# A change to a kernel

A Trainium2 kernel in raw Bass. Each change is traced through the code before it is run; then its result is given, and at the end why.

## The inputs

From the reference program:

~~~python
D_MODEL = 1024
BATCH = 1
SEQ = 256
DEPTH = 2
CHUNK = 64
N_A_LAYERS = DEPTH // 2
N_B_LAYERS = DEPTH - N_A_LAYERS
SSM_EXPAND = 2
D_INNER = SSM_EXPAND * D_MODEL
SSM_HEAD_DIM = 64
SSM_HEADS = D_INNER // SSM_HEAD_DIM
SSM_GROUPS = 8
SSM_HEADS_PER_GROUP = SSM_HEADS // SSM_GROUPS
D_STATE = 128
D_CONV = 4
CONV_DIM = D_INNER + 2 * SSM_GROUPS * D_STATE
D_IN_PROJ = 2 * D_INNER + 2 * SSM_GROUPS * D_STATE + SSM_HEADS
DT_MIN = 1e-3
DT_MAX = 1e-1
SB_HEADS = 16
SB_HEAD_DIM = D_MODEL // SB_HEADS
SB_WIDTH = SB_HEADS * SB_HEAD_DIM
Q_BLOCK = 128
D_FF = 4 * D_MODEL
DEEPNORM_ALPHA = (2 * DEPTH) ** 0.25
DEEPNORM_BETA = (8 * DEPTH) ** -0.25
LN_EPS = 1e-5
RMS_EPS = 1e-5
DEPTH_2 = 1
H_A = 8
HD_A = 64
W_A = H_A * HD_A
MOBA_BLOCK = 256
MOBA_TOPK = 3
Q_CHUNK = 64
NUM_BUCKETS = 32
MAX_EXACT = NUM_BUCKETS // 2
MAX_DISTANCE = 128
H_B = 4
HD_B = 128
W_B = H_B * HD_B
CONV_K = 4
DN_CHUNK = 64
N_GROUPS = 4
EXPERTS_PER_GROUP = 8
TOPK_IN_GROUP = 2
D_FF_EXPERT = 256
def setup_inputs(seed=0):
    out = dict(first_inputs(seed))
    for name, value in second_inputs(seed + 1).items():
        if name != "x":
            out[name + "_2"] = value
    return out
def setup_inputs(seed=0):
    import zlib
    import numpy as np
    out = dict(_drawn_inputs(seed))
    spreads = {}
    factors = {'ssm_conv_b': 3.473,
     'rel_bias_2': 3.225,
     'final_norm_w_2': 7.716,
     'norm1_w_2': 8.0,
     'norm2_w_2': 5.204,
     'b_mod_2': 3.135,
     'onorm_w_2': 8.0,
     'b_rg_2': 8.0,
     'b_re_2': 45.626}
    for name, (base, spread) in spreads.items():
        noise = np.random.default_rng([zlib.crc32(name.encode()), seed]).standard_normal(out[name].shape)
        drawn = base * np.exp(spread * noise) if base else spread * noise
        out[name] = jnp.asarray(drawn.astype(out[name].dtype))
    for name, factor in factors.items():
        out[name] = (out[name] * factor).astype(out[name].dtype)
    return out
~~~

## The kernel

This version passes the check below. Parts that the changes do not touch are left out, as marked.

~~~python
from contextlib import ExitStack
import concourse.bass as bass
from concourse import mybir
F32 = mybir.dt.float32
F32R = mybir.dt.float32r
ACT = mybir.ActivationFunctionType
ALU = mybir.AluOpType
AX_X = mybir.AxisListType.X
P = 128
T = 256
TT = T // P
D = 1024
KD = D // P
ALPHA = 4.0 ** 0.25
# ... lines 15 to 29 left out
COUNTS = [("in", 24), ("out", 8), ("mod0", 4), ("mlp0", 32), ("mod1", 4), ("k", 4), ("q", 4), ("v", 4), ("o", 4),
          ("mod2", 4), ("mlp1", 32), ("mod3", 4), ("qa", 2), ("ka", 2), ("va", 2), ("conv2", 6), ("zb", 2), ("gate", 8),
          ("mod4", 4), ("up_a", 2), ("up_b", 2), ("wout2", 4), ("mod5", 4), ("moe", 96)]
FIRST = {}
_n = 0
for _name, _count in COUNTS:
    FIRST[_name] = _n
# ... lines 37 to 61 left out
def unit(first, p, i=0, per=0):
    u = first + p
    return u // RING + i * (per // RING), u % RING
def wait(eng, sem, value):
    if isinstance(value, int) and value <= 0:
        return
    eng.wait_ge(sem, value)
# ... lines 69 to 75 left out
def build(nc, x, weights, small, consts, levels, onehot, cols, rows, ln_rows, rms_rows, b_mod, rel_bias, out):
    with ExitStack() as ctx:
# ... lines 78 to 82 left out
        PS = ctx.enter_context(nc.psum_tensor("banks", [P, 8, 512], F32))
# ... lines 84 to 94 left out
        ln_row = at("ln_gain_bias", 128, [P, 2, D])
# ... lines 96 to 101 left out
        before = const[:, slice(*CONST["before"])]
# ... lines 103 to 105 left out
        stats = tiny[:, 0:24].rearrange("p (t c s) -> p t c s", t=2, c=2)
        mv = tiny[:, 24:28].rearrange("p (t s) -> p t s", t=2)
        veps, rstd, nmean = tiny[:, 28:30], tiny[:, 30:32], tiny[:, 32:34]
# ... lines 109 to 137 left out
        pre = at("pre_norm", 176, [P, TT, D])
# ... lines 139 to 146 left out
        mod = at("mod", 136, [P, 6, D])
# ... lines 148 to 150 left out
        hn = at("normed", 128, [P, TT, D])
# ... lines 152 to 192 left out
        mm_a = at("mix", 176, [P, TT, D])
# ... lines 194 to 218 left out
        S = Signals()
# ... lines 220 to 226 left out
        def _(sp):
            sp.dma_start(h[:, :, :], x.rearrange("(t p) d -> p t d", p=P)).then_inc(S["x_in"], 16)
            sp.dma_start(const[:, :], consts).then_inc(S["x_in"], 16)
# ... lines 230 to 249 left out
        def _(act):
            A = act.activation
            step = Steps(act, S["act_step"])
            def split(q, j):
# ... lines 254 to 256 left out
                wait(act, S["unit_done"], 4 * q + j - 3)
                A(hi[j][:, :], raw[j][:, :], ACT.Copy).then_inc(S["w_hi_done"], 1)
            def to_T(r, banks=4):
                for n in range(4):
                    act.wait_ge(S["tr_done"], 4 * r + n + 1)
                    A(hTh[:, 4 * (n % 2):4 * (n % 2) + 4, n // 2 * P:(n // 2 + 1) * P],
                      tr_bank(n, banks + n), ACT.Copy).then_inc(S["tr_hi"], 1)
            def softplus(n, ready, before=0):
                act.wait_ge(S[ready[0]], ready[1])
                step(A(st[:, 0:n], sx[:, 0:n], ACT.Abs))
                A(st[:, 0:n], st[:, 0:n], ACT.Exp, scale=-1.0).then_inc(S[ready[2]], 1)
                act.wait_ge(S[ready[2]], before + 1)
                A(sw[:, 0:n], st[:, 0:n], ACT.Ln, bias=1.0).then_inc(S[ready[2]], 1)
            to_T(0)
# ... lines 271 to 278 left out
            def conv(i, j, q):
                u0 = FIRST["in"] + j
                act.wait_ge(S["unit_done"], 4 * i + j + 1)
# ... lines 282 to 293 left out
            for i in range(4, 6):
                if i == 5:
                    step(A(rr["a_log"], rr["a_log"], ACT.Exp))
                    softplus(64, ("dt_read", 1, "dt_exp"))
                for j in range(RING):
                    n = 4 * i + j - 16
                    act.wait_ge(S["unit_done"], 4 * i + j + 1)
# ... lines 301 to 332 left out
            def layer_norm(r):
                for t in range(TT):
                    act.wait_ge(S["ln_norm_in"], TT * r + t + 1)
                    A(pre[:, t, :], pre[:, t, :], ACT.Identity, bias=nmean[:, t:t + 1], scale=rstd[:, t:t + 1]
                      ).then_inc(S["ln_norm"], 1)
            def mlp(m, first):
                def relu(j, q, s, i, n):
                    act.wait_ge(S["unit_done"], 4 * q + s + 1)
# ... lines 341 to 364 left out
            layer_norm(0)
            to_T(1, 0)
            plain_splits(FIRST["mod0"], 4)
            mlp(0, FIRST["mlp0"])
            layer_norm(1)
            to_T(2)
            plain_splits(FIRST["mod1"], 4)
            for n in range(8):
                q, j = unit(FIRST["k"], n)
                act.wait_ge(S["unit_done"], 4 * q + j + 1)
# ... lines 375 to 378 left out
            for c in range(2):
# ... lines 380 to 382 left out
                act.wait_ge(S["unit_done"], 4 * q + j + 1)
# ... lines 384 to 398 left out
                    act.wait_ge(S["sb_lw"], p)
                    A(wbuf[(p - 1) % 2][:, :, :], wbuf[(p - 1) % 2][:, :, :], ACT.Exp).then_inc(S["sb_w"], 1)
                if p >= 2:
                    o_high(p - 2)
            act.wait_ge(S["sb_lw"], SB_PAIRS)
            A(wbuf[1][:, :, :], wbuf[1][:, :, :], ACT.Exp).then_inc(S["sb_w"], 1)
            o_high(SB_PAIRS - 2)
            o_high(SB_PAIRS - 1)
            plain_splits(FIRST["o"], 4)
            layer_norm(2)
            to_T(3, 0)
            plain_splits(FIRST["mod2"], 4)
            mlp(1, FIRST["mlp1"])
            layer_norm(3)
# ... lines 413 to 419 stand in the diff
                        act.wait_ge(S["moe_done"], t + 1)
                    A(pre[:, t, :], h[:, t, :], ACT.Square, accum_out=ms8[:, t:t + 1]).then_inc(S["rms_sq"], 1)
            rms(0)
            to_T(4)
            plain_splits(FIRST["mod3"], 4)
# ... lines 425 to 431 stand in the diff
                A((qaT, kaT)[n // 2][:, 2 * (n % 2):2 * (n % 2) + 2, :],
                  PS[:, n, :].rearrange("p (c t) -> p c t", c=2), ACT.Copy, scale=(0.125, 1.0)[n // 2]
                  ).then_inc(S["qk_read"], 1)
                split(q + 1, j)
            plain_splits(FIRST["va"], 1)
            q, j = unit(FIRST["va"], 1)
            act.wait_ge(S["unit_done"], 4 * q + j + 1)
            for t in range(TT):
                A(va[:, t, :], PS[:, 4 + t, :], ACT.Copy).then_inc(S["v_read"], 1)
            split(q + 1, j)
            for n in range(6):
                q, j = unit(FIRST["conv2"], n)
                act.wait_ge(S["unit_done"], 4 * q + j + 1)
                for c in range(2):
# ... lines 446 to 453 left out
            act.wait_ge(S["unit_done"], 4 * q + j + 1)
# ... lines 455 to 457 left out
            for c in range(4):
                plain_splits(FIRST["gate"] + 2 * c, 1)
                q, j = unit(FIRST["gate"], 2 * c + 1)
                act.wait_ge(S["unit_done"], 4 * q + j + 1)
# ... lines 462 to 487 left out
            act.wait_ge(S["small_read"], 4 + 1)
# ... lines 489 to 512 left out
            to_T(5)
            plain_splits(FIRST["wout2"], 4)
            rms(1)
            to_T(6, 0)
# ... lines 517 to 524 left out
            def moe(nt):
# ... lines 526 to 529 left out
                def silu(q, s, e, n):
                    act.wait_ge(S["unit_done"], 4 * q + s + 1)
# ... lines 532 to 573 left out
            act.wait_ge(S["small_read"], 6 + 1)
# ... lines 575 to 581 left out
        def _(pe):
# ... lines 583 to 587 left out
            def unit_T(q, j, xT, outs):
                pe.wait_ge(S["w_lo_done"], 4 * q + j + 1)
                w = [t[:, :].rearrange("p (k f) -> p k f", k=KD) for t in (hi[j], lo[j])]
                for c in range(2):
                    for k in range(KD):
                        last = product(outs[c], [t[:, k, c * P:(c + 1) * P] for t in w],
                                       [f(k) for f in xT], k == 0, k == KD - 1)
                last.then_inc(S["unit_done"], 1)
            def unit_N(q, j, xT, k0, ks, outs, start, stop, nt=TT):
                pe.wait_ge(S["w_lo_done"], 4 * q + j + 1)
                w = [t[:, :].rearrange("p (k f) -> p k f", k=ks) for t in (hi[j], lo[j])]
                for t in range(nt):
                    for c in range(4 // ks):
                        for k in range(ks):
                            last = product(outs[c][t], [f(k0 + k)[:, t * P:(t + 1) * P] for f in xT],
# ... lines 603 to 613 stand in the diff
                    last.then_inc(S["tr_done"], 1)
                pe.wait_ge(S["tr_lo"], 4 * r + 4)
# ... lines 616 to 622 stand in the diff
                        last = product(outs[t], [f(k)[:, t * P:(t + 1) * P] for f in hT],
                                       [s[:, k, c0:c0 + n] for s in (wsh, wsl)], k == 0, k == KD - 1)
                return last
            def in_unit(q, j):
                unit_T(q, j, hT, [PS[:, j, c * T:(c + 1) * T] for c in range(2)])
            for j in range(RING):
                in_unit(0, j)
            with pe.Fori(1, 5) as i:
                for j in range(RING):
                    pe.wait_ge(S["conv_done"], 4 * i + j - 3)
                    in_unit(i, j)
            pe.wait_ge(S["small_lo_done"], 1)
            small_product([PS[:, 4, 0:32], PS[:, 4, 32:64]], 0, 32).then_inc(S["small_mm"], 1)
            for j in range(RING):
                pe.wait_ge(S["z_done"], j + 1)
# ... lines 638 to 645 left out
            pe.wait_ge(S["small_read"], 2)
# ... lines 647 to 716 left out
            def mod_units(k, bank):
                for n in range(4):
                    q, j = unit(FIRST[f"mod{k}"], n)
# ... lines 720 to 724 left out
                    last.then_inc(S["unit_done"], 1)
# ... lines 726 to 728 left out
            def mlp(m, first):
# ... lines 730 to 732 left out
                def down(q, s, n, start=False, stop=False):
                    unit_N(q, s, tiles(aTh[n % 2], aTl[n % 2]), 0, 2, outs, start, stop)
                def round_of(i, n, k):
                    for e in range(n, n + k):
                        if not (isinstance(i, int) and 4 * i + e < 4):
                            pe.wait_ge(S["relu_done"], CHUNKS * m + 4 * i + e - 3)
                        up(*unit(first, 2 * e - 1, i, 8), e)
                        if isinstance(i, int) and 4 * i + e == 1:
                            pe.wait_ge(S["mod_read"], 2 if m == 0 else 6)
                        pe.wait_ge(S["act_lo"], CHUNKS * m + 4 * i + e)
                        down(*unit(first, 2 * e, i, 8), e - 1, isinstance(i, int) and 4 * i + e == 1)
                up(*unit(first, 0), 0)
                round_of(0, 1, 4)
                with pe.Fori(1, 3) as i:
                    round_of(i, 1, 4)
# ... lines 748 to 758 stand in the diff
                    pe.wait_ge(S["mod_read"], 4)
                unit_T(*unit(FIRST["k"], n), hT, [PS[:, n % 4, c * T:(c + 1) * T] for c in range(2)])
            for n in range(4):
                unit_N(*unit(FIRST["v"], n), hT, 4 * (n % 2), 4,
                       [[PS[:, 4 + 2 * (n // 2) + t, :] for t in range(TT)]], n % 2 == 0, n % 2 == 1)
            def sb_scores(p):
                wait(pe, S["sb_zl"], p - 1)
                for c in range(2):
                    k, r, o = kT[64 * c:64 * c + 64, p, :], qT[64 * c:64 * c + 64, p, :], PS[:, 2 * (p % 2) + c, :]
                    mm(o[:, 0:T], k[:, 0:P], r, start=True, stop=True)
                    last = mm(o[:, T:T + P], k[:, P:T], r[:, P:T], start=True, stop=True)
                last.then_inc(S["sb_z"], 1)
            def sb_sums(p):
                pe.wait_ge(S["sb_mask"], p + 1)
                wait(pe, S["sb_lw"], p)
# ... lines 774 to 784 left out
                    mm(o, V[:, 0, n:n + 64], w[:, 0:T], start=True, stop=False)
                    last = mm(o[:, P:T], V[:, 1, n:n + 64], w[:, T:T + P], start=False, stop=True)
                last.then_inc(S["sb_o"], 1)
            pe.wait_ge(S["kq_read"], 8)
            pe.wait_ge(S["v_read"], 4)
            sb_scores(0)
            for p in range(SB_PAIRS):
                if p < SB_PAIRS - 1:
                    sb_scores(p + 1)
                sb_sums(p)
                if p >= 1:
                    sb_values(p - 1)
            sb_values(SB_PAIRS - 1)
            for n in range(4):
                pe.wait_ge(S["oT_lo_done"], 4 * (n % 2) + 4)
# ... lines 800 to 810 stand in the diff
            pe.wait_ge(S["pool_init"], 1 + 1)
            mm(PS[0:H_A, 7, 0:TABLE_W], relb[:, :], tabs[:, 0:TABLE_W], start=True, stop=True
               ).then_inc(S["small_mm"], 1)
            for n in range(4):
                unit_T(*unit(FIRST["qa"], n), hT, [PS[:, n, c * T:(c + 1) * T] for c in range(2)])
            for n in range(2):
                unit_N(*unit(FIRST["va"], n), hT, 4 * n, 4, [[PS[:, 4 + t, :] for t in range(TT)]], n == 0, n == 1)
            for n in range(6):
                pe.wait_ge(*(S["qk_read"], n + 1) if n < 4 else (S["conv_done"], 16 + n - 3))
                unit_T(*unit(FIRST["conv2"], n), hT, [PS[:, n % 4, c * T:(c + 1) * T] for c in range(2)])
            pe.wait_ge(S["small_read"], 2 + 1)
            pe.wait_ge(S["tab_sb"], 1)
            for n in range(2):
                unit_N(*unit(FIRST["zb"], n), hT, 4 * n, 4, [[PS[:, 6 + t, :] for t in range(TT)]], n == 0, n == 1)
# ... lines 825 to 882 left out
            pe.wait_ge(S["small_read"], 4 + 1)
# ... lines 884 to 937 left out
            pe.wait_ge(S["vn_sb"], 2)
            four(0, 0, lambda n: tile(4 + n, 1), lambda n: S1[:, n, :]).then_inc(S["ks_mm"], 1)
            four(1, 0, lambda n: tile(n, 1), lambda n: S1[:, n, :]).then_inc(S["ks_mm"], 1)
            four(3, 0, lambda n: PT[:, n, :], lambda n: vn0[:, n, :]).then_inc(S["o_mm"], 1)
            pe.wait_ge(S["r1_done"], 1)
            four(2, 1, lambda n: XiT[:, n, :], lambda n: R[:, n - 4, :]).then_inc(S["vn_mm"], 1)
            pe.wait_ge(S["vn_sb"], 3)
            four(4, 1, lambda n: PT[:, n, :], lambda n: R[:, n - 4, :]).then_inc(S["o_mm"], 1)
            pe.wait_ge(S["o_scaled"], 1)
            for t in range(TT):
                for n in range(H_B):
                    last = pe.transpose(tr_bank(0, 5 + t)[:, n, :], ob[:, t, n * P:(n + 1) * P], ident)
                last.then_inc(S["yb_tr"], 1)
            pe.wait_ge(S["yb_lo"], 2)
# ... lines 952 to 963 stand in the diff
            mm(PS[:, 2, 0:4], before, oh[:, 0, :], start=True, stop=True)
            mm(PS[:, 2, 4:8], ones, oh[:, 0, :], start=True, stop=False)
            mm(PS[:, 2, 4:8], before, oh[:, 1, :], start=False, stop=True)
            mm(PS[:, 2, 8:12], ones, oh[:, 0, :], start=True, stop=False)
            mm(PS[:, 2, 8:12], ones, oh[:, 1, :], start=False, stop=True).then_inc(S["small_mm"], 1)
            b = FIRST["moe"]
            def moe(nt):
                xT = tiles(hgh, hgl) if nt == 1 else hT
                outs = [[PS[:, 3 + (c if nt == 1 else 2 * c + t), :] for t in range(nt)] for c in range(2)]
                def gate_up(q, s, half, n):
                    unit_N(q, s, xT, 4 * half, 4, [[PS[:, n % 2 if nt == 1 else t, :] for t in range(nt)]],
                           half == 0, half == 1, nt)
                def transposes(e, n):
                    pe.wait_ge(S["gu_done"], nt * (e + 1))
# ... lines 978 to 987 left out
                def gather_group(g):
                    for half in range(2):
                        if half or not (isinstance(g, int) and g == 0):
                            pe.wait_ge(S["tr_lo"], 28 + 2 * g + half)
                        for c in range(4):
                            for t in range(TT):
                                d = (4 * half + c) * P
                                last = mm(tr_bank(0, 7)[:, c, :], hn[:, t, d:d + P],
# ... lines 996 to 1032 left out
                if nt == 1:
# ... lines 1034 to 1046 left out
                    pe.wait_ge(S["small_read"], 7 + 1)
# ... lines 1048 to 1054 left out
            pe.wait_ge(S["small_read"], 6 + 1)
# ... lines 1056 to 1061 left out
        def _(dve):
            tt, ts, stt = dve.tensor_tensor, dve.tensor_scalar, dve.scalar_tensor_tensor
# ... lines 1064 to 1069 left out
            def to_T(r, banks=4):
                for n in range(4):
                    dve.wait_ge(S["tr_hi"], 4 * r + n + 1)
                    a = (slice(None), slice(4 * (n % 2), 4 * (n % 2) + 4), slice(n // 2 * P, (n // 2 + 1) * P))
                    tt(hTl[a], tr_bank(n, banks + n), hTh[a].bitcast(F32), ALU.subtract).then_inc(S["tr_lo"], 1)
            def softplus(out, n, s, before=0):
                dve.wait_ge(s, before + 1)
                step(ts(su[:, 0:n], st[:, 0:n], 1.0, None, ALU.add))
                step(ts(sv[:, 0:n], su[:, 0:n], -1.0, None, ALU.add))
                step(tt(sv[:, 0:n], st[:, 0:n], sv[:, 0:n], ALU.subtract))
                step(dve.reciprocal(su[:, 0:n], su[:, 0:n]))
                step(tt(sv[:, 0:n], sv[:, 0:n], su[:, 0:n], ALU.mult))
                dve.wait_ge(s, before + 2)
                step(tt(sv[:, 0:n], sv[:, 0:n], sw[:, 0:n], ALU.add))
                step(stt(out, sx[:, 0:n], 0.0, sv[:, 0:n], ALU.max, ALU.add))
            to_T(0)
# ... lines 1086 to 1092 left out
            with dve.Fori(0, 4) as i:
                for j in range(RING):
                    dve.wait_ge(S["conv_first"], 8 * i + 2 * j + 2)
                    for c in range(2):
                        ct = 8 * i + 2 * j + c
                        for b in range(1, 4):
                            a = acc[j % 2][:, c, b:T]
                            last = stt(a, PS[:, j, c * T:(c + 1) * T - b], cc["conv_w"][:, bass.ds(4 * ct + 3 - b, 1)],
                                       a, ALU.mult, ALU.add)
# ... lines 1102 to 1109 left out
            tt(sx.rearrange("p (t n) -> p t n", t=TT), PS[:, 4, 0:64].rearrange("p (t n) -> p t n", t=TT),
               rr["dt_bias"].rearrange("p (o n) -> p o n", o=1).to_broadcast([P, TT, 32]), ALU.add
               ).then_inc(S["dt_read"], 1)
            softplus(dt_all, 64, S["dt_exp"])
            stt(da_all.rearrange("p (t n) -> p t n", t=TT), dt_all.rearrange("p (t n) -> p t n", t=TT), -1.0,
# ... lines 1115 to 1119 left out
            ts(ncs, PS[:, 5, 0:64], -1.0, None, ALU.mult).then_inc(S["small_read"], 1)
            dve.wait_ge(S["csT_done"], 1)
            tt(csT_lo[:, :], PS[0:32, 6, 0:T], csT_hi[:, :].bitcast(F32), ALU.subtract).then_inc(S["small_read"], 1)
# ... lines 1123 to 1130 left out
            def decay_arg(hp):
                dve.wait_ge(S["csb_done"], hp + 1)
                wait(dve, S["y_done"], hp - 2)
                for c in range(2):
                    n, o = 2 * hp + c, PS[:, 2 + hp % 2, c * T:(c + 1) * T]
                    stt(dec[hp % 3][:, c, 0:T], o, ncs[:, n:n + 1], mask_neg, ALU.add, ALU.add)
                    last = stt(dec[hp % 3][:, c, T:T + P], o[:, P:T], ncs[:, 32 + n:33 + n], mask_neg[:, 0:P],
                               ALU.add, ALU.add)
                last.then_inc(S["d_read"], 1)
            def skip(hp):
                dve.wait_ge(S["y_done"], hp + 1)
                wait(dve, S["yg_done"], hp - 1)
                stt(ysk[hp % 2][:, :], xbcT[:, hp, :], cc["skip"][:, hp:hp + 1], PS[:, 4 + hp % 2, 0:T], ALU.mult,
                    ALU.add).then_inc(S["y_read"], 1)
            def mean_square(g):
                dve.wait_ge(S["ms_done"], g + 1)
                ts(yrs[:, 2 * g:2 * g + 2], PS[:, 6 + g % 2, 0:2], 1.0 / 256, RMS_EPS, ALU.mult, ALU.add
                   ).then_inc(S["ms_read"], 1)
            def y_norm(g):
                dve.wait_ge(S["ms_wide"], g + 1)
                for c in range(2):
                    ct = 2 * g + c
                    stt(zT[:, ct, :], zT[:, ct, :], cc["norm_w"][:, ct:ct + 1], PS[:, 6 + g % 2, T:2 * T], ALU.mult,
# ... lines 1154 to 1170 left out
            y_norm(GROUPS - 3)
            y_low(GROUPS - 4)
            mean_square(GROUPS - 2)
            y_low(GROUPS - 3)
            y_norm(GROUPS - 2)
            mean_square(GROUPS - 1)
            y_low(GROUPS - 2)
            y_norm(GROUPS - 1)
            y_low(GROUPS - 1)
            def plain_splits(first, count):
                for p in range(count):
                    q, j = unit(first, p)
                    split(q + 1, j)
            def layer_norm(r, last_unit, banks):
                dve.wait_ge(S["unit_done"], last_unit)
# ... lines 1186 to 1193 stand in the diff
                    dve.wait_ge(S["ln_rstd"], TT * r + t + 1)
# ... lines 1195 to 1203 stand in the diff
                    tt(sbuf[n % 2][:, :], rbuf[n % 2][:, :], rbuf[n % 2][:, :], ALU.mult).then_inc(S["sq2_done"], 1)
                def low(j, n):
                    dve.wait_ge(S["act_hi"], j + 1)
                    tt(aTl[n % 2][:, :, :], sbuf[n % 2][:, :].rearrange("p (c t) -> p c t", c=2),
                       aTh[n % 2][:, :, :].bitcast(F32), ALU.subtract).then_inc(S["act_lo"], 1)
                j0 = CHUNKS * m
                square(j0, 0)
                q, s = unit(first, 0)
                split(q + 1, s)
                low(j0, 0)
                def round_of(i, n, k):
                    for e in range(n, n + k):
                        q, s = unit(first, 2 * e - 1, i, 8)
                        square(j0 + e + 4 * i, e)
                        split(q + 1, s)
# ... lines 1219 to 1226 left out
            def mod_read(k, bank):
                dve.wait_ge(S["mod_in"], 16)
                dve.wait_ge(S["unit_done"], FIRST[f"mod{k}"] + 4)
                for c in range(2):
                    a = mod[:, k, 512 * c:512 * c + 512]
                    tt(a, a, PS[:, bank + c, :], ALU.add).then_inc(S["mod_read"], 1)
                plain_splits(FIRST[f"mod{k}"], 4)
            plain_splits(FIRST["out"], 8)
            layer_norm(0, FIRST["mod0"], 0)
            to_T(1, 0)
            mod_read(0, 4)
            mlp(0, FIRST["mlp0"])
            layer_norm(1, FIRST["mod1"], 4)
            to_T(2)
# ... lines 1241 to 1246 left out
            for p in range(SB_PAIRS + 1):
                if p < SB_PAIRS:
# ... lines 1249 to 1251 left out
                    stt(n[:, :, :], z, 0.0, abuf[p % 2][:, :, :], ALU.max, ALU.add).then_inc(S["sb_nlo"], 1)
# ... lines 1253 to 1263 left out
            plain_splits(FIRST["o"], 4)
            layer_norm(2, FIRST["mod2"], 0)
            to_T(3, 0)
            mod_read(2, 4)
            mlp(1, FIRST["mlp1"])
            def norm_gain(r):
                dve.wait_ge(S["rms_rows_in"], 16 * r + 16)
                dve.wait_ge(S["mod_read"], 4 if r == 0 else 10)
                step(stt(mod[:, 3 * r + 1, :], mod[:, 3 * r + 1, :], 1.0, rms_row[r][:, :], ALU.add, ALU.mult))
            norm_gain(0)
            layer_norm(3, FIRST["mod3"], 4)
            def rms(r):
                for t in range(TT):
                    dve.wait_ge(S["rms_sq"], TT * r + t + 1)
                    ts(veps[:, t:t + 1], ms8[:, t:t + 1], 1.0 / D, EPS2, ALU.mult, ALU.add).then_inc(S["ln_var"], 1)
# ... lines 1279 to 1286 stand in the diff
                            ).then_inc(S["fin_ready"], 1)
            rms(0)
            to_T(4)
            mod_read(3, 0)
            dve.wait_ge(S["small_mm"], 2 + 1)
            dve.tensor_copy(bg, PS[:, 6, 0:16].rearrange("p (t n) -> p t n", t=TT)).then_inc(S["small_read"], 1)
            dve.wait_ge(S["small_read"], 2 + 1)
            tt(sx[:, 0:8].rearrange("p (t n) -> p t n", t=TT), bg[:, :, 4:8],
               rr["dt_bias2"].rearrange("p (o n) -> p o n", o=1).to_broadcast([P, TT, 4]), ALU.add
               ).then_inc(S["small_read"], 1)
            softplus(gdec, 8, S["dt_exp"], 2)
            stt(gdec.rearrange("p (t n) -> p t n", t=TT), gdec.rearrange("p (t n) -> p t n", t=TT), -1.0,
                rr["a_log2"].rearrange("p (o n) -> p o n", o=1).to_broadcast([P, TT, 4]), ALU.mult, ALU.mult
                ).then_inc(S["g_done"], 1)
            dve.wait_ge(S["small_mm"], 3 + 1)
# ... lines 1302 to 1304 left out
            for n in range(6):
                q, j = unit(FIRST["conv2"], n)
                dve.wait_ge(S["conv_first"], 32 + 2 * n + 2)
                for c in range(2):
                    for b in range(1, 4):
                        k = 4 * (2 * n + c) + 3 - b
                        a = acc2[n % 2][:, c, b:T]
                        last = stt(a, PS[:, n % 4, c * T:(c + 1) * T - b], cc["conv2_w"][:, k:k + 1], a, ALU.mult,
                                   ALU.add)
# ... lines 1314 to 1343 left out
            def per(v, n=P):
                return v.rearrange("p (n o) -> p n o", o=1).to_broadcast([P, v.shape[1], n])
            dve.wait_ge(S["small_mm"], 4 + 1)
            ts(l2r, PS[:, 0, 0:16], EPS2, None, ALU.add).then_inc(S["l2_ms"], 1)
            dve.wait_ge(S["small_mm"], 5 + 1)
            ts(ncum, PS[:, 1, 0:8], -1.0, None, ALU.mult).then_inc(S["small_read"], 1)
            dve.wait_ge(S["small_read"], 4 + 1)
            for t in range(TT):
                dve.wait_ge(S["gb_mm"], t + 1)
                for n in range(H_B):
                    m = 4 * t + n
                    last = stt(LT[:, m, :], tr_bank(0, 4 + t)[:, n, :], ncum[:, m:m + 1], mask_neg[:, 0:P], ALU.add,
                               ALU.add)
# ... lines 1357 to 1360 left out
            for n in range(4):
                dve.wait_ge(S["l2_bc"], n + 1)
                a = qkvT[:, 2 * n:2 * n + 2, :]
                stt(a, a, 128.0 ** -0.5 if n < 2 else 1.0, PS[:, n, :].rearrange("p (c t) -> p c t", c=2), ALU.mult,
# ... lines 1365 to 1376 left out
            tt(R[:, :, :], tr_bank(0, 6), per(beta[:, 0:4]), ALU.mult).then_inc(S["vk_read"], 1)
# ... lines 1378 to 1381 left out
            for t in range(TT):
                dve.wait_ge(S["m_tr"], t + 1)
                tt(Xi[:, 4 * t:4 * t + 4, :], tr_bank(0, 4 + t), per(beta[:, 4 * t:4 * t + 4]), ALU.mult
# ... lines 1385 to 1403 left out
            for n in range(H_B):
                last = stt(R[:, n, :], tr_bank(0, 0)[:, n, :], necum[:, 4 + n:5 + n], v1[:, n, :], ALU.mult, ALU.add)
            step(last)
            tt(R[:, :, :], R[:, :, :], per(beta[:, 4:8]), ALU.mult).then_inc(S["r1_done"], 1)
            dve.wait_ge(S["ks_mm"], 2)
            dve.wait_ge(S["o_part"], 2)
            for n in range(H_B):
                o = ob[:, 1, n * P:(n + 1) * P]
                last = stt(o, tr_bank(0, 1)[:, n, :], ecum[:, 4 + n:5 + n], o, ALU.mult, ALU.add)
# ... lines 1413 to 1417 left out
            ts(rs8, rs8, 1.0 / P, EPS2, ALU.mult, ALU.add).then_inc(S["o_stat"], 1)
            dve.wait_ge(S["o_rstd"], 1)
            step(tt(o8, o8, per(rs8), ALU.mult))
# ... lines 1421 to 1428 left out
            dve.wait_ge(S["unit_done"], FIRST["wout2"])
            for t in range(TT):
                for c in range(2):
                    s = slice(512 * c, 512 * c + 512)
                    tt(mm_a[:, t, s], PS[:, 2 * c + t, :], gate_a[:, t, s], ALU.mult)
                    last = tt(gate_b[:, t, s], PS[:, 4 + 2 * c + t, :], gate_b[:, t, s], ALU.mult)
                last.then_inc(S["up_part"], 1)
            to_T(5)
            plain_splits(FIRST["wout2"], 4)
            def residual(r, last_unit, banks, gate):
                dve.wait_ge(S["unit_done"], last_unit)
                for t in range(TT):
                    for c in range(2):
                        s = slice(512 * c, 512 * c + 512)
                        last = tt(pre[:, t, s], PS[:, banks + 2 * c + t, :], gate[:, s], ALU.mult)
                    last.then_inc(S["res_t"], 1)
            residual(0, FIRST["mod5"], 0, mod[:, 2, :])
            rms(1)
            to_T(6, 0)
# ... lines 1448 to 1456 left out
            tt(lg[:, :, :], PS[:, 0, 0:128].rearrange("p (t n) -> p t n", t=TT)[:, :, 0:36],
               rr["b_route"].rearrange("p (o n) -> p o n", o=1).to_broadcast([P, TT, 36]), ALU.add
               ).then_inc(S["small_read"], 1)
            dve.wait_ge(S["small_read"], 5 + 1)
# ... lines 1461 to 1471 left out
            step(stt(leg, oh1, NEG, leg, ALU.mult, ALU.add))
# ... lines 1473 to 1476 left out
            step(ts(rsc[:, 12:14], rsc[:, 10:12], 1.0, None, ALU.add))
# ... lines 1478 to 1482 left out
            step(tt(oh1, oh1, oh2, ALU.add))
# ... lines 1484 to 1491 left out
            dve.tensor_copy(most[:, :], place[:, 12:13]).then_inc(S["small_read"], 1)
            dve.wait_ge(S["small_read"], 6 + 1)
            b = FIRST["moe"]
            def moe(nt):
# ... lines 1496 to 1499 left out
                def gated(e, n):
                    for t in range(nt):
# ... lines 1502 to 1505 left out
                        stt(ubuf[n % 2][:, s], PS[:, n % 2 if nt == 1 else t, 256:512], w, gbuf[n % 2][:, s],
# ... lines 1507 to 1512 left out
                def add_group(g):
                    for t in range(TT):
                        dve.wait_ge(S["sc_mm"], 2 * g + t + 1)
                        a = h[:, t, :].rearrange("p (c n) -> p c n", c=2)
                        tt(a, a, PS[:, 5:7, :], ALU.add).then_inc(S["sc_read"], 1)
                def group(g):
# ... lines 1519 to 1536 left out
                    if nt == 1:
                        dve.wait_ge(S["unit_done"], 4 * q + s + 1)
                        tt(yg[:, :].rearrange("p (c n) -> p c n", c=2), PS[:, 3:5, :],
                           mod[:, 5, :].rearrange("p (c n) -> p c n", c=2), ALU.mult).then_inc(S["yg_sb"], 1)
                    split(q + 1, s)
                dve.wait_ge(S["pool_init"], 2 + 1)
                if nt == 1:
# ... lines 1544 to 1550 left out
                    dve.tensor_copy(slot_comb[:, :], PS[:, 2, 0:32]).then_inc(S["small_read"], 1)
                    dve.wait_ge(S["small_read"], 7 + 1)
# ... lines 1553 to 1561 left out
                else:
                    dve.wait_ge(S["unit_done"], UNITS)
                    for t in range(TT):
                        for c in range(2):
                            s = slice(512 * c, 512 * c + 512)
                            step2(tt(pre[:, t, s], PS[:, 3 + 2 * c + t, :], mod[:, 5, s], ALU.mult), 2 * t + c + 1)
                        tt(h[:, t, :], h[:, t, :], pre[:, t, :], ALU.add).then_inc(S["moe_done"], 1)
# ... lines 1569 to 1579 left out
        def _(pool):
# ... lines 1581 to 1586 left out
                pool.wait_ge(S["ms_read"], g + 1)
                a = yrs[:, 2 * g:2 * g + 2]
                pool.tensor_tensor(a, a, mhalf[:, 0:2], ALU.pow).then_inc(S["y_rstd"], 1)
            for hp in range(PAIRS):
                pool.wait_ge(S["exp_done"], hp + 1)
                pool.wait_ge(S["cb_read"], hp // 2 + 1)
                d = dec[hp % 3][:, :, :]
                pool.tensor_tensor(d, d, cbs[hp // 2 % 2][:, :].rearrange("p (o n) -> p o n", o=1
                                                                          ).to_broadcast([P, 2, 384]),
                                   ALU.mult).then_inc(S["m_ready"], 1)
                if hp >= 1:
                    gated(hp - 1)
                if hp % 2 == 0 and hp >= 6:
                    y_rstd((hp - 6) // 2)
            gated(PAIRS - 1)
# ... lines 1602 to 1608 stand in the diff
                    pool.dma_start(mod[:, :, :].rearrange("p a d -> p (a d)"), b_mod.to_broadcast([P, 6 * D])
                                   ).then_inc(S["mod_in"], 16)
                for t in range(TT):
                    pool.wait_ge(S["ln_var"], TT * r + t + 1)
# ... lines 1613 to 1623 stand in the diff
                        last = pool.tensor_tensor(b[:, c, a:a + P], b[:, c, a:a + P], before, ALU.mult)
                return last
            for p in range(SB_PAIRS + 1):
                if p < SB_PAIRS:
                    pool.wait_ge(S["sb_zl"], p + 1)
                    masked(nbuf[p % 2]).then_inc(S["sb_mask"], 1)
# ... lines 1630 to 1656 stand in the diff
            pool.wait_ge(S["tab_out"], 16)
            pool.wait_ge(S["unit_done"], FIRST["mod4"])
            pool.dma_start(hank[:, :, 0:P], bass.AP(table_dram, P, [[1, P], [TABLE_W, H_A], [1, P]])
                           ).then_inc(S["hank_in"], 16)
            pool.dma_start(hank[:, :, P:384], bass.AP(table_dram, 0, [[1, P], [TABLE_W, H_A], [1, T]])
                           ).then_inc(S["hank_in"], 16)
            pool.dma_start(rms_row[1][:, :], rms_rows[:, D:2 * D].to_broadcast([P, D])).then_inc(S["rms_rows_in"], 16)
            pool.wait_ge(S["l2_ms"], 1)
            pool.tensor_tensor(l2r, l2r, mhalf[:, 0:1].to_broadcast([P, 16]), ALU.pow).then_inc(S["l2_rstd"], 1)
            def wide(m):
                return m.rearrange("p (o n) -> p o n", o=1).to_broadcast([P, 4, P])
            for t in range(TT):
                pool.wait_ge(S["kk_read"], t + 1)
                a = Ub[:, 4 * t:4 * t + 4, :]
                pool.tensor_tensor(a, a, wide(before), ALU.mult).then_inc(S["kk_masked"], 1)
# ... lines 1672 to 1674 left out
                for t in range(TT):
                    pool.wait_ge(S["n_read"], t + 1)
                    if m >= 2:
                        pool.wait_ge(S["u_mm"], 2 * (m - 1) + t - 1)
                    b = slice(4 * t, 4 * t + 4)
                    pool.tensor_tensor(LT[:, b, :], NT[:, b, :], wide(lev[:, m, :]), ALU.mult
                                       ).then_inc(S["lt_done"], 1)
            pool.wait_ge(S["o_stat"], 1)
            pool.tensor_tensor(rs8, rs8, mhalf, ALU.pow).then_inc(S["o_rstd"], 1)
            for t in range(TT):
                pool.wait_ge(S["up_part"], t + 1)
                pool.tensor_tensor(mm_a[:, t, :], mm_a[:, t, :], gate_b[:, t, :], ALU.add).then_inc(S["mix_ready"], 1)
            def residual(r):
                for t in range(TT):
                    pool.wait_ge(S["res_t"], TT * r + t + 1)
# ... lines 1690 to 1696 stand in the diff
            pool.wait_ge(S["pool_init"], 2 + 1)
            rms(2)
def _tiles(w, k):
    return w.reshape(k, P, -1).transpose(1, 0, 2).reshape(P, -1)
def _pack(np, inputs):
    units = []
    def wide(w):
        units.extend(_tiles(w[:, n:n + 256], KD) for n in range(0, w.shape[1], 256))
    def deep(w):
        units.extend(_tiles(w[k:k + 512, n:n + 512], 4)
                     for n in range(0, w.shape[1], 512) for k in range(0, w.shape[0], 512))
    def mlp(w1, w2):
        for j in range(CHUNKS + 1):
            if j < CHUNKS:
                units.append(_tiles(w1[:, 256 * j:256 * j + 256], KD))
            if j >= 1:
                units.append(_tiles(w2[256 * (j - 1):256 * j], 2))
    def mod(k):
# ... lines 1715 to 1719 left out
    mod(0)
    mlp(inputs["mlp_w1"][0], inputs["mlp_w2"][0])
    mod(1)
# ... lines 1723 to 1726 left out
    mod(2)
    mlp(inputs["mlp_w1"][1], inputs["mlp_w2"][1])
    mod(3)
# ... lines 1730 to 1735 left out
    mod(4)
# ... lines 1737 to 1739 left out
    mod(5)
# ... lines 1741 to 1792 left out
~~~

## The check

Each version is built for the chip and then run in the instruction-level simulator with its race detector on. The run must end, and the outputs must be finite and agree with the reference within bounds. A version can fail by a data race, a semaphore race, a deadlock, NaN or inf, wrong values, a read of memory that it has not written, or a refusal by the build. The simulator fills memory that was never written with NaN and refuses most reads of bytes that still belong to an earlier tile.

## Change 1, to the kernel above

~~~diff
--- before.py
+++ after.py
@@ -413,7 +413,7 @@
             def rms(r):
                 for t in range(TT):
                     if r == 0:
-                        act.wait_ge(S["h_ready"], 6 + t + 1)
+                        act.wait_ge(S[("h_ready", "h1_ready")[t]], 4)
                     elif r == 1:
                         act.wait_ge(S["res_done"], t + 1)
                     else:
@@ -425,7 +425,7 @@
             act.wait_ge(S["small_read"], 2 + 1)
             A(beta.rearrange("p (t n) -> p t n", t=TT), bg[:, :, 0:4], ACT.Sigmoid).then_inc(S["small_act"], 1)
             step(A(rr["a_log2"], rr["a_log2"], ACT.Exp))
-            softplus(8, ("small_read", 4, "dt_exp"), 2)
+            softplus(8, ("small_read", 2 + 2, "g_exp"))
             for n in range(4):
                 q, j = unit(FIRST["qa"], n)
                 act.wait_ge(S["unit_done"], 4 * q + j + 1)
@@ -603,11 +603,11 @@
                                            [s[:, k, 512 * c:512 * c + 512] for s in w],
                                            start and k == 0, stop and k == ks - 1)
                 last.then_inc(S["unit_done"], 1)
-            def to_T(r, source, ready, value, banks=4, per=1):
+            def to_T(r, source, ready, banks=4):
                 for n in range(4):
                     t, k = n // 2, 4 * (n % 2)
                     if k == 0:
-                        pe.wait_ge(S[ready], value + per * t)
+                        pe.wait_ge(S[ready[t][0]], ready[t][1])
                     for c in range(4):
                         last = pe.transpose(tr_bank(n, banks + n)[:, c, :], source[:, t, (k + c) * P:(k + c + 1) * P],
                                             ident)
@@ -616,7 +616,7 @@
             def tiles(*parts):
                 return [lambda k, s=s: s[:, k, :] for s in parts]
             hT = tiles(hTh, hTl)
-            to_T(0, h, "x_in", 32, per=0)
+            to_T(0, h, (("x_in", 32), ("x_in", 32)))
             def small_product(outs, c0, n):
                 for t in range(TT):
                     for k in range(KD):
@@ -748,11 +748,11 @@
                 round_of(3, 1, 3)
                 pe.wait_ge(S["act_lo"], CHUNKS * m + CHUNKS)
                 down(*unit(first, 31), 15, False, True)
-            to_T(1, h, "h_ready", 1, 0)
+            to_T(1, h, (("h_ready", 1), ("h1_ready", 1)), 0)
             mlp(0, FIRST["mlp0"])
             pe.wait_ge(S["relu_done"], CHUNKS)
             mod_units(1, 2)
-            to_T(2, h, "h_ready", 3)
+            to_T(2, h, (("h_ready", 2), ("h1_ready", 2)))
             for n in range(8):
                 wait(pe, S["kq_read"], n - 3)
                 if n == 2:
@@ -800,11 +800,11 @@
                 unit_N(*unit(FIRST["o"], n), tiles(oTh, oTl), 4 * (n % 2), 4,
                        [[PS[:, 2 * (n // 2) + t, :] for t in range(TT)]], n % 2 == 0, n % 2 == 1)
             mod_units(2, 4)
-            to_T(3, h, "h_ready", 5, 0)
+            to_T(3, h, (("h_ready", 3), ("h1_ready", 3)), 0)
             mlp(1, FIRST["mlp1"])
             pe.wait_ge(S["relu_done"], 2 * CHUNKS)
             mod_units(3, 0)
-            to_T(4, hn, "hn_ready", 1)
+            to_T(4, hn, (("h_ready", 4 + 1), ("h1_ready", 4 + 1)))
             pe.wait_ge(S["mod_read"], 8)
             small_product([PS[:, 6, 0:8], PS[:, 6, 8:16]], 32, 8).then_inc(S["small_mm"], 1)
             pe.wait_ge(S["tab_in"], 32)
@@ -952,12 +952,12 @@
             for n in range(4):
                 unit_N(*unit(FIRST["up_a"], n), (tiles(yaTh, yaTl), tiles(ybTh, ybTl))[n // 2], 0, 4,
                        [[PS[:, 4 * (n // 2) + 2 * (n % 2) + t, :] for t in range(TT)]], True, True)
-            to_T(5, mm_a, "mix_ready", 2, per=0)
+            to_T(5, mm_a, (("mix_ready", 1), ("mix_ready", 2)))
             for n in range(4):
                 unit_N(*unit(FIRST["wout2"], n), hT, 4 * (n % 2), 4,
                        [[PS[:, 2 * (n // 2) + t, :] for t in range(TT)]], n % 2 == 0, n % 2 == 1)
             mod_units(5, 4)
-            to_T(6, hn, "hn_ready", 3, 0)
+            to_T(6, hn, (("h_ready", 4 + 2), ("h1_ready", 4 + 2)), 0)
             small_product([PS[:, 0, 0:36], PS[:, 0, 64:100]], 40, 36).then_inc(S["small_mm"], 1)
             pe.wait_ge(S["rt_done"], 1)
             oh = route[:, 0, :, 0:4]
@@ -1186,8 +1186,11 @@
                 for t in range(TT):
                     for c in range(2):
                         s = slice(512 * c, 512 * c + 512)
-                        step(stt(pre[:, t, s], h[:, t, s], ALPHA, PS[:, banks + 2 * c + t, :], ALU.mult, ALU.add))
-                        step(dve.bn_stats(stats[:, t, c, :], pre[:, t, s]))
+                        last = stt(pre[:, t, s], h[:, t, s], ALPHA, PS[:, banks + 2 * c + t, :], ALU.mult, ALU.add)
+                    step(last)
+                    for c in range(2):
+                        last = dve.bn_stats(stats[:, t, c, :], pre[:, t, 512 * c:512 * c + 512])
+                    step(last)
                     step(dve.bn_aggr(mv[:, t, :], stats[:, t, :, :].rearrange("p c s -> p (c s)")))
                     ts(veps[:, t:t + 1], mv[:, t, 1:2], LN_EPS, None, ALU.add).then_inc(S["ln_var"], 1)
                 for t in range(TT):
@@ -1195,9 +1198,11 @@
                     stt(nmean[:, t:t + 1], mv[:, t, 0:1], -1.0, rstd[:, t:t + 1], ALU.mult, ALU.mult
                         ).then_inc(S["ln_norm_in"], 1)
                 dve.wait_ge(S["row_in"], 16 * r + 16)
-                for t in range(TT):
-                    dve.wait_ge(S["ln_norm"], TT * r + t + 1)
-                    tt(pre[:, t, :], pre[:, t, :], ln_row[:, 0, :], ALU.mult).then_inc(S["ln_gain"], 1)
+                dve.wait_ge(S["ln_norm"], TT * r + 1)
+                tt(pre[:, 0, :], pre[:, 0, :], ln_row[:, 0, :], ALU.mult).then_inc(S["ln_gain"], 1)
+                dve.wait_ge(S["ln_norm"], TT * r + 2)
+                step(tt(pre[:, 1, :], pre[:, 1, :], ln_row[:, 0, :], ALU.mult))
+                tt(h[:, 1, :], pre[:, 1, :], ln_row[:, 1, :], ALU.add).then_inc(S["h1_ready"], 1)
             def mlp(m, first):
                 def square(j, n):
                     dve.wait_ge(S["relu_done"], j + 1)
@@ -1279,8 +1284,13 @@
                 for t in range(TT):
                     dve.wait_ge(S["ln_rstd"], 8 + TT * r + t + 1)
                     if r < 2:
-                        stt(hn[:, t, :], h[:, t, :], rstd[:, t:t + 1], mod[:, 3 * r + 1, :], ALU.mult, ALU.mult
-                            ).then_inc(S["rms_t"], 1)
+                        normed = stt(hn[:, t, :], h[:, t, :], rstd[:, t:t + 1], mod[:, 3 * r + 1, :], ALU.mult,
+                                     ALU.mult)
+                        if t == 0:
+                            normed.then_inc(S["rms_t"], 1)
+                        else:
+                            step(normed)
+                            tt(hn[:, 1, :], hn[:, 1, :], mod[:, 3 * r, :], ALU.add).then_inc(S["h1_ready"], 1)
                     else:
                         dve.wait_ge(S["final_in"], 16)
                         stt(fin[:, t, :], h[:, t, :], rstd[:, t:t + 1], final_row[:, :], ALU.mult, ALU.mult
@@ -1602,7 +1612,8 @@
             for g in range(5, GROUPS):
                 y_rstd(g)
             def layer_norm(r, free):
-                pool.wait_ge(*free)
+                for signal, value in free:
+                    pool.wait_ge(signal, value)
                 pool.dma_start(ln_row[:, :, :].rearrange("p a d -> p (a d)"),
                                ln_rows[r:r + 1, :].to_broadcast([P, 2 * D])).then_inc(S["row_in"], 16)
                 if r == 0:
@@ -1613,11 +1624,10 @@
                     pool.tensor_tensor(rstd[:, t:t + 1], veps[:, t:t + 1], mhalf[:, 0:1], ALU.pow
                                        ).then_inc(S["ln_rstd"], 1)
                 pool.wait_ge(S["row_in"], 16 * r + 16)
-                for t in range(TT):
-                    pool.wait_ge(S["ln_gain"], TT * r + t + 1)
-                    pool.tensor_tensor(h[:, t, :], pre[:, t, :], ln_row[:, 1, :], ALU.add).then_inc(S["h_ready"], 1)
-            layer_norm(0, (S["unit_done"], FIRST["mod0"]))
-            layer_norm(1, (S["h_ready"], TT))
+                pool.wait_ge(S["ln_gain"], r + 1)
+                pool.tensor_tensor(h[:, 0, :], pre[:, 0, :], ln_row[:, 1, :], ALU.add).then_inc(S["h_ready"], 1)
+            layer_norm(0, [(S["unit_done"], FIRST["mod0"])])
+            layer_norm(1, [(S["h_ready"], 1), (S["h1_ready"], 1)])
             def masked(b):
                 for c in range(2):
                     for a in (0, T):
@@ -1630,27 +1640,27 @@
                 if p >= 1:
                     pool.wait_ge(S["sb_w"], p)
                     masked(wbuf[(p - 1) % 2]).then_inc(S["sb_wm"], 1)
-            layer_norm(2, (S["h_ready"], 2 * TT))
+            layer_norm(2, [(S["h_ready"], 2), (S["h1_ready"], 2)])
             pool.wait_ge(S["unit_done"], FIRST["mod2"])
             pool.dma_start(rms_row[0][:, :], rms_rows[:, 0:D].to_broadcast([P, D])).then_inc(S["rms_rows_in"], 16)
-            layer_norm(3, (S["h_ready"], 3 * TT))
+            layer_norm(3, [(S["h_ready"], 3), (S["h1_ready"], 3)])
             def rms(r):
                 for t in range(TT):
                     pool.wait_ge(S["ln_var"], 8 + TT * r + t + 1)
                     pool.tensor_tensor(rstd[:, t:t + 1], veps[:, t:t + 1], mhalf[:, 0:1], ALU.pow
                                        ).then_inc(S["ln_rstd"], 1)
                 if r < 2:
-                    for t in range(TT):
-                        pool.wait_ge(S["rms_t"], TT * r + t + 1)
-                        pool.tensor_tensor(hn[:, t, :], hn[:, t, :], mod[:, 3 * r, :], ALU.add
-                                           ).then_inc(S["hn_ready"], 1)
-            pool.wait_ge(S["h_ready"], 4 * TT)
+                    pool.wait_ge(S["rms_t"], r + 1)
+                    pool.tensor_tensor(hn[:, 0, :], hn[:, 0, :], mod[:, 3 * r, :], ALU.add
+                                       ).then_inc(S["h_ready"], 1)
+            pool.wait_ge(S["h_ready"], 4)
             pool.memset(relb[32:33, :], 1.0).then_inc(S["pool_init"], 1)
             pool.wait_ge(S["pool_init"], 1 + 1)
             pool.dma_start(relb[0:32, :], rel_bias).then_inc(S["tab_in"], 16)
             pool.dma_start(tabs[:, 0:TABLE_W], onehot).then_inc(S["tab_in"], 16)
             rms(0)
-            pool.wait_ge(S["hn_ready"], 2)
+            pool.wait_ge(S["h_ready"], 4 + 1)
+            pool.wait_ge(S["h1_ready"], 4 + 1)
             pool.dma_start(lev[:, :, :].rearrange("p a b -> p (a b)"), levels).then_inc(S["lev_in"], 16)
             pool.wait_ge(S["tab_sb"], 1)
             pool.dma_start(table_dram[:, :], tabs[0:H_A, TABLE_W:2 * TABLE_W]).then_inc(S["tab_out"], 16)
@@ -1690,7 +1700,8 @@
                     pool.tensor_tensor(h[:, t, :], h[:, t, :], pre[:, t, :], ALU.add).then_inc(S["res_done"], 1)
             residual(0)
             rms(1)
-            pool.wait_ge(S["hn_ready"], 4)
+            pool.wait_ge(S["h_ready"], 4 + 2)
+            pool.wait_ge(S["h1_ready"], 4 + 2)
             pool.iota(slots[:, :], pattern=[[1, P]], base=0, channel_multiplier=0,
                       allow_small_or_imprecise_dtypes=True).then_inc(S["pool_init"], 1)
             pool.dma_start(final_row[:, :], rms_rows[:, 2 * D:3 * D].to_broadcast([P, D])).then_inc(S["final_in"], 16)
~~~

### Trace

1. The hunks, in order.
 - ACT `rms(0)`: waits `h_ready`/`h1_ready` at 4 instead of `h_ready` 7, 8.
 - ACT second `softplus`: `("small_read", 2 + 2, "g_exp")`, `before` falls to 0; it was `"dt_exp"`, 2.
 - PE `to_T`: `ready` becomes a pair of (signal, value) per `t`; the calls 0 to 6 are restated, and call 5 gets `("mix_ready", 1), ("mix_ready", 2)`.
 - DVE `layer_norm`: the `step` calls are grouped, and the gain and add for `t = 1` move onto DVE, signalling `h1_ready`.
 - DVE `rms`: the `t = 1` add of `mod[:, 3 * r, :]` moves onto DVE, signalling `h1_ready`.
 - Pool `layer_norm`, `rms`: only `t = 0` remains, with `ln_gain` at `r + 1` and `rms_t` at `r + 1`; `hn_ready` folds into `h_ready`; the waits before DMAs and iota are restated.

2. ACT `rms(0)`. Pool increments `h_ready` once per `layer_norm`, so four calls give 4; DVE likewise gives `h1_ready` 4. The `rms` increments come after: `h_ready` 5 and 6, `h1_ready` 5 and 6. The old numbers were two per call, 7 and 8. The new waits match tile by tile, so `t = 0` reads h[:,0] from Pool and `t = 1` reads h[:,1] from DVE.

3. `softplus`. The ACT body does `.then_inc(S[ready[2]], 1)` after the Exp, waits `S[ready[2]]` at `before + 1`, then increments again after the Ln.
 - First call: `softplus(64, ("dt_read", 1, "dt_exp"))` takes `dt_exp` to 1, then 2. DVE `softplus(dt_all, 64, S["dt_exp"])` waits for 1 and 2. This pair meets.
 - Second call, new: `g_exp` goes to 1, ACT waits for 1, then it goes to 2. ACT does not block on itself.
 - Its DVE partner, `softplus(gdec, 8, S["dt_exp"], 2)`, stands outside every hunk. Its body opens with `dve.wait_ge(s, before + 1)`, which is `dt_exp >= 3`, and later `before + 2`, which is `dt_exp >= 4`.
 Is there another printed increment of `dt_exp`? The only ones printed are in ACT `softplus`, and only the first call still names it, so the count stops at 2. In the passing code the second call supplied exactly 3 and 4, so a further hidden increment would have let DVE pass before the Exp or Ln ran. The DVE wait for 3 is therefore never met.

4. What hangs behind that wait. On DVE the queue is in order: after it come `g_done`, the wait on `small_mm` 4, the conv2 taps and everything later. ACT goes on into the qa units, and its `split` needs the DVE half, because PE waits `w_lo_done`, a count that comes from the DVE-side `split` calls in the passing layout. DVE also owns the later residuals, the gating and `moe_done`, which ACT waits for with `act.wait_ge(S["moe_done"], t + 1)`. So the run cannot reach its end. The definition of `Signals` is left out; the names are read as separate semaphores, as every other use treats them.

5. Does DVE reach that point at all? Its earlier changed code must run. `layer_norm(r)`: two `stt` write the halves of pre[:,t], one `step` follows, two `bn_stats` write separate columns of `stats`, another `step`, then `bn_aggr`.
 Could a `bn_stats` read a half whose `stt` has not landed? The `step` on the second `stt` waits for the later of two instructions on a queue that the Trainium skill's PSUM page describes as strict FIFO, and the first went through the same pipe ahead of it. The same reasoning covers the two `bn_stats` before `bn_aggr`.
 Then `ln_norm` 2r+1, gain for tile 0, `ln_gain` r+1; `ln_norm` 2r+2, gain for tile 1 through `step`, then the add into h[:,1]. For r=0 the Pool wait is `ln_gain` 1, for r=3 it is 4; each call has one increment. Pool pushes `ln_rstd` for both tiles before this wait, so no cycle arises here. These four passes complete.

6. `ln_row` reloads. The row DMA for r=1 waits `h_ready` 1 and `h1_ready` 1. Both engines have then read row 1 of `ln_row`; the gain reads of row 0 precede those adds, on DVE directly and through `ln_gain` for Pool. r=2 waits 2 and 2, r=3 waits 3 and 3. No reload comes early.

7. `hn` is placed at 128, as is `ln_row`. Can DVE write hn[:,0] or hn[:,1] while Pool still reads `ln_row[:, 1, :]` in the fourth `layer_norm`? DVE first waits `rms_sq`, which ACT sets only after `h_ready` 4, the completion of Pool's last add. The DVE readers of `ln_row` are covered by the `step` before the tile 1 add, and by `h1_ready` 4 for that add before hn[:,1], since `rms_sq` for `t = 1` follows it. That overlap is ordered.

8. DVE `rms` at `t = 1`: `step(normed)` precedes the in-place add, all operands are SBUF fp32, and `mod[:, 3 * r, :]` holds index 0 or 3. For r=0, `norm_gain(0)` waits `mod_read` 4, by which index 0 has been read out on DVE; for r=1 it waits 10. PE `to_T(4)` waits 5/5 and `to_T(6)` 6/6, and those come from `rms` r=0 and r=1. The counts agree.

9. `to_T(5)` deserves a hand run. Before, it waited `mix_ready` 2 at both tiles. Now n=0 and n=1 need only `mix_ready` 1, which Pool sets after `up_part` 1. DVE at `t = 1` then reads banks `2 * c + t` = 1, 3 and `4 + 2 * c + t` = 5, 7. PE with `banks=4` writes bank `4 + n`: n=0 gives 4, whose DVE reader ended with `up_part` 1, but n=1 gives bank 5, which DVE may still be reading at `t = 1`. The printed waits do not order these two. By the Trainium skill's PSUM page, two engines on one bank and quadrant collide. This is a real second fault, but it lies after `wout2` preparation, far past step 3, and DVE never gets to `up_part`.

10. The remaining edits: `to_T(0)` keeps 32 for both tiles; `to_T(1..3)` wait 1, 2, 3 on each signal and match the layer counts. Pool's `memset` of `relb` waits `h_ready` 4, and the lev DMA and iota wait 5/5 and 6/6 on both signals. Nothing stops there.

11. Weighing. The unordered bank 5 access of step 9 is possible only if the run gets that far. The wait of step 3 is unmet on every schedule and sits earlier, right after `mod_read(3, 0)`. The forecast is a hang: DVE stuck at `dt_exp >= 3` while the count stays at 2.

Verdict before the run: it deadlocks (chance of passing: 3 in 100).

### Result

The version deadlocked.

~~~text
DeadlockException: Deadlock detected!
simulate(): machine quiescent with 45 timeline(s) still parked — deadlock:
  core 0 I-1249: parked on SemWait { wait: SyncWait { sync_type: semaphore, id: 100, ant_name: Some("raw_ready0"), wait_mode: sem_ge_imm, wait_value: Some(560), wait_reg: None }, receive_overhead_ns: 4 }
  core 0 I-12959: parked on SemWait { wait: SyncWait { sync_type: semaphore, id: 121, ant_name: Some("dt_exp"), wait_mode: sem_ge_imm, wait_value: Some(3), wait_reg: None }, receive_overhead_ns: 7 }
  core 0 I-14688: parked on SemWait { wait: SyncWait { sync_type: semaphore, id: 205, ant_name: Some("tab_sb"), wait_mode: sem_ge_imm, wait_value: Some(1), wait_reg: None }, receive_overhead_ns: 8 }
  core 0 I-14778: parked on SemWait { wait: SyncWait { sync_type: semaphore, id: 106, ant_name: Some("w_lo_done"), wait_mode: sem_ge_reg, wait_value: None, wait_reg: Some("SP_tmp_200") }, receive_overhead_ns: 0 }
  core 0 I-6922: parked on SemWait { wait: SyncWait { sync_type: semaphore, id: 106, ant_name: Some("w_lo_done"), wait_mode: sem_ge_imm, wait_value: Some(133), wait_reg: None }, receive_overhead_ns: 29 }
[cut]
~~~

## Trying a fix

Step 3 found it: I-12959 is parked on `dt_exp` at 3, the first wait of `softplus(gdec, 8, S["dt_exp"], 2)`. That call must follow ACT to `g_exp` and restart at 0. Step 9's bank 5 overlap needs `mix_ready` 2 at tile 0. The message is cut.

~~~diff
--- before.py
+++ after.py
@@ -953,5 +953,5 @@
                 unit_N(*unit(FIRST["up_a"], n), (tiles(yaTh, yaTl), tiles(ybTh, ybTl))[n // 2], 0, 4,
                        [[PS[:, 4 * (n // 2) + 2 * (n % 2) + t, :] for t in range(TT)]], True, True)
-            to_T(5, mm_a, (("mix_ready", 1), ("mix_ready", 2)))
+            to_T(5, mm_a, (("mix_ready", 2), ("mix_ready", 2)))
             for n in range(4):
                 unit_N(*unit(FIRST["wout2"], n), hT, 4 * (n % 2), 4,
@@ -1305,5 +1305,5 @@
                rr["dt_bias2"].rearrange("p (o n) -> p o n", o=1).to_broadcast([P, TT, 4]), ALU.add
                ).then_inc(S["small_read"], 1)
-            softplus(gdec, 8, S["dt_exp"], 2)
+            softplus(gdec, 8, S["g_exp"])
             stt(gdec.rearrange("p (t n) -> p t n", t=TT), gdec.rearrange("p (t n) -> p t n", t=TT), -1.0,
                 rr["a_log2"].rearrange("p (o n) -> p o n", o=1).to_broadcast([P, TT, 4]), ALU.mult, ALU.mult
~~~

ACT raises `g_exp` to 1 and 2, and DVE now waits for exactly these, so `g_done` and the work behind it can proceed. With `mix_ready` 2, Pool has passed `up_part` 2, so every DVE read of banks 4 to 7 ends before `to_T(5)` writes there. Both signals already build. The remaining risk is a fault later in the run, such as a left-out wait that still uses old `h_ready` counts; the printed counts agree. Chance of passing: 88 in 100.

The patched version passed the check.

The run confirms that `g_exp` on both engines lets the kernel finish; the patched version was not run on a chip. The patch cures the fault and keeps the change's new signal. The `mix_ready` line gives up the overlap of tile 0's transposes with tile 1's work. Its need was not tested alone: it rests on step 9's reading of `tr_bank`, whose definition is left out.

## Why change 1 failed

A wait is met only by increments on the semaphore that it names. Before the change both second `softplus` calls named `dt_exp` and passed 2 as `before`, so the increments matched the waits.

A chip would hang as well. The Trainium skill's hang page lists an unsatisfiable set of semaphore waits as a cause, and no increment arrives on hardware either.

The trace in hindsight. The forecast was right, and by the true cause, which step 3 decided. Step 1 is wrong in one detail: the gain for `t = 1` was on DVE before the change, and only the add moved there from Pool.

Step 4 read `g_exp` as a semaphore of its own without the definition of `Signals`; the parked wait on `dt_exp` bears that out. Its chain through `split` rested on partly omitted lines; the parked `w_lo_done` waits fit it.

Step 9's second fault on bank 5 was not reached: the hang comes first. It assumed that `tr_bank(n, banks + n)` lies in bank `banks + n`, a definition not printed. The patched version does not have it: `mix_ready` 2 follows `up_part` 2, after DVE's reads of banks 5 and 7. No run tried `mix_ready` 1 with the hang cured.

To carry over. When increments move from one semaphore to another, find every wait on either one, on every engine, and recount whether each value waited for is still reached, and by the increments that the wait is meant to follow.
